# A change to a kernel

A Trainium2 kernel in raw Bass. Each change is traced through the code before it is run; then its result is given, and at the end why.

## The inputs

From the reference program:

~~~python
D_MODEL = 1024
BATCH = 1
SEQ = 512
DEPTH = 2
DEC_BATCH = 8
DEC_SEQ = 4
PAST_LEN = 4096
PAGE_SIZE = 128
N_MIXERS = 2
N_POOL_LAYERS = (DEPTH + N_MIXERS - 1) // N_MIXERS
N_LRU_LAYERS = DEPTH // N_MIXERS
POOL_GROUPS = 4
POOL_WINDOWS = (2, 4, 8, 16)
POOL_GW = D_MODEL // POOL_GROUPS
POOL_BUF = max(POOL_WINDOWS) - 1
LRU_WIDTH = D_MODEL
LRU_BLOCKS = 4
LRU_BW = LRU_WIDTH // LRU_BLOCKS
CONV_WIDTH = 4
LRU_C = 8.0
N_EXPERTS = 16
N_EXPERT_GROUPS = 4
EXPERTS_PER_GROUP = N_EXPERTS // N_EXPERT_GROUPS
TOP_K = 2
D_FF = 512
EPS = 1e-6
kernel_name = "hybrid_pool_rglru_shared_router_moe_adaln_step"
~~~

The reference program's inputs, by name, type and shape:

~~~text
x_prompt: float32 [1, 512, 1024]
x_sample: float32 [8, 4, 1024]
c_prompt: float32 [1, 1024]
c_sample: float32 [8, 1024]
state_pool_buf: float32 [1, 8, 15, 1024]
state_conv_buf: float32 [1, 8, 3, 1024]
state_lru_h: float32 [1, 8, 1024]
w_mod: float32 [2, 1024, 6144]
b_mod: float32 [2, 6144]
norm_g: float32 [2, 2, 1024]
pool_w: float32 [1, 4, 256, 256]
pool_scale: float32 [1, 1024]
lru_w_x: float32 [1, 1024, 1024]
lru_b_x: float32 [1, 1024]
lru_w_y: float32 [1, 1024, 1024]
lru_b_y: float32 [1, 1024]
conv_w: float32 [1, 4, 1024]
conv_b: float32 [1, 1024]
lru_w_a: float32 [1, 4, 256, 256]
lru_b_a: float32 [1, 1024]
lru_w_i: float32 [1, 4, 256, 256]
lru_b_i: float32 [1, 1024]
lru_lambda: float32 [1, 1024]
lru_w_out: float32 [1, 1024, 1024]
lru_b_out: float32 [1, 1024]
router_w: float32 [1024, 16]
router_b: float32 [16]
moe_w_gate: float32 [2, 16, 1024, 512]
moe_w_up: float32 [2, 16, 1024, 512]
moe_w_down: float32 [2, 16, 512, 1024]
final_g: float32 [1024]
~~~

## The kernel

This version passes the check below. Parts that the changes do not touch are left out, as marked.

~~~python
from contextlib import ExitStack
import concourse.bass as bass
from concourse import mybir
P = 128
ALU = mybir.AluOpType
ACT = mybir.ActivationFunctionType
F32 = mybir.dt.float32
BF16 = mybir.dt.bfloat16
I32 = mybir.dt.int32
AX = mybir.AxisListType.X
POOL_WINDOWS = (2, 4, 8, 16)
LRU_C = 8.0
EPS = 1e-6
BIG = 1e30
GELU = ACT.Gelu_apprx_tanh
def hybrid_trunk_kernel(nc, x_prompt, x_sample, c_prompt, c_sample, state_pool_buf, state_conv_buf, state_lru_h,
                        w_mod, b_mod, norm_g, pool_w, pool_scale, lru_w_x, lru_b_x, lru_w_y, lru_b_y,
                        conv_w, conv_b, lru_w_a, lru_b_a, lru_w_i, lru_b_i, lru_lambda, lru_w_out, lru_b_out,
                        router_w, router_b, moe_w_gate, moe_w_up, moe_w_down, final_g,
                        y_prompt, y_sample, new_pool_prompt, new_pool_sample, new_conv_prompt, new_conv_sample,
                        new_h_prompt, new_h_sample):
    _, S, D = x_prompt.shape
    NB, SS, _ = x_sample.shape
    NS = NB * SS
    T = S + NS
    DC = D // P
    NQ = 1 + NB
    DEPTH = w_mod.shape[0]
    NM = 6 * DC
    PB = state_pool_buf.shape[2]
    CW = conv_w.shape[1]
    CH = CW - 1
    NE, F = moe_w_gate.shape[1], moe_w_gate.shape[3]
    FC = F // P
    NG = 4
    EG = NE // NG
    HALF = 512
    H2 = T // 2
    HP = S - H2
    NT = (T + P - 1) // P
    TW = [min(P, T - j * P) for j in range(NT)]
    NPT = S // P
    NOV = (2 * T - NE) // P
    NL = NE + NOV
    RING = 6
    UNIT = DC * HALF
    assert UNIT == FC * D and D == 2 * HALF and S == HALF and F == HALF
    MOD_ROT = w_mod.shape[2] // HALF // RING
    NOWHERE = 4000
    with ExitStack() as ctx:
        def sb(name, shape, dt=F32):
            return ctx.enter_context(nc.sbuf_tensor(name, shape, dt))
        def sem(name):
            return ctx.enter_context(nc.semaphore(name))
        WORK = 18688
        ring = [sb(f"ring{i}", [P, UNIT]) for i in range(RING)]
        xT = sb("xT", [P, DC, T])
        hT = sb("hT", [P, DC, T])
# ... lines 59 to 65 left out
        VEC = ["norm_g0", "norm_g1", "norm_g2", "norm_g3", "pool_scale", "final_g", "b_x", "b_y",
# ... lines 67 to 102 left out
        bank = [ctx.enter_context(nc.psum_tensor(f"bank{i}", [P, HALF], F32)) for i in range(8)]
        def vec(name, c=None):
            n = VEC.index(name) if name in VEC else {"lam": len(VEC), "b_out": len(VEC) + 1}[name]
            return vecT[:, n * DC:(n + 1) * DC] if c is None else vecT[:, n * DC + c:n * DC + c + 1]
        def mrow_of(u):
            return (mrow_last if u >= (DEPTH * MOD_ROT - 1) * RING else mrow)[u % 2]
        def area(at, n):
            return work[:, at:at + n], at + n
# ... lines 111 to 176 left out
        NBLK, BW = lru_w_a.shape[1], lru_w_a.shape[2]
        BC = BW // P
# ... lines 179 to 185 left out
        def xcT_rows(n):
            return xcT.rearrange("p c t -> p (c t)")[:, n * D:(n + 1) * D]
        aT = hT
        h_rows = [nc.dram_tensor(f"h_rows{l}", [T, D], F32).ap() for l in range(DEPTH)]
        y_rows = [nc.dram_tensor(f"y_rows{l}", [2 * T, D], F32).ap() for l in range(DEPTH)]
        x_rows = nc.dram_tensor("x_rows", [T, D], F32).ap()
        gate_rows = nc.dram_tensor("gate_rows", [NS + 1, D], F32).ap()
# ... lines 193 to 195 left out
        act_step = sem("act_step")
        pool_step = sem("pool_step")
        in_loaded = sem("in_loaded")
        state_loaded = sem("state_loaded")
# ... lines 200 to 220 left out
        x_done = sem("x_done")
        x_out = sem("x_out")
        lru_used = sem("lru_used")
        conv_done = sem("conv_done")
        gates_done = sem("gates_done")
        a_ready = sem("a_ready")
        gates_read = sem("gates_read")
        mult_done = sem("mult_done")
        waits_seen = sem("waits_seen")
# ... lines 230 to 249 left out
        ROUTE = ["logits_done", "logits_out", "logits", "lmax", "ex", "count_in", "counts", "turn", "turn_out",
                 "rows_stored0", "rows_stored1", "places", "list_in", "list_out", "list_ready", "y_scaled",
                 "y_summed", "y_turned", "y_added"]
        TILE = ["toks_ready", "yrows_ready", "gathered0", "gathered1", "tx_done", "xe_copied", "g_done", "u_done", "silu_done",
# ... lines 254 to 259 left out
        def stage_end(eng, name):
            passed[name] += 1
            eng.drain().then_inc(gate_sem, 1)
            eng.wait_ge(gate_sem, 4 * passed[name])
        SMALL = ((b_mod.rearrange("l (r p) -> (l r) p", p=P), 0, 0), (norm_g.rearrange("l n (r p) -> (l n r) p", p=P), 1, 0),
# ... lines 265 to 267 left out
        N_SMALL = len(SMALL) + 2
        def param_groups():
            return [[(rows[0:DEPTH * NM, 0, :], 0)], [(rows[0:96, 1, :], 0)], [(rows[0:40, 2, :], 0)],
                    [(rows[0:NQ * DC, 3, :], 0)]]
        def state_groups():
            def cut(n, h, c):
                return st_rows[0:h, n, c * P:(c + 1) * P]
            return [[(cut(0, NB * PB, c), (c % 4) * NB * PB) for c in range(4 * g, 4 * g + 4)] for g in range(2)] + [
                [(cut(1, NB * CH, c), c * NB * CH) for c in range(DC)], [(cut(2, NB, c), c * NB) for c in range(DC)]]
        def x_groups():
            return [[(xtok[:, j, c * P:(c + 1) * P], j * P) for j in range(NPT)] for c in range(DC)] + [
                [(xtok_s[0:NS, c * P:(c + 1) * P], c * NS) for c in range(DC)]]
# ... lines 280 to 293 left out
            def load_mod(l, r, prev):
                src = w_mod[l].rearrange("(k p) n -> p k n", p=P)
                for s in range(RING):
                    wait_free(prev, s)
                    at = (r * RING + s) * HALF
                    sp.dma_start(ring[s][:, :].rearrange("p (k n) -> p k n", k=DC),
                                 src[:, :, at:at + HALF]).then_inc(slot_loaded[s], 16)
            def load_expert(l, e, b, loaded, wait):
                for part, w in enumerate((moe_w_gate, moe_w_up, moe_w_down)):
                    s = 3 * b + part
                    wait(s)
                    one = w[l][bass.ds(e, 1)]
                    src = one.rearrange("o (k p) n -> p (o k) n", p=P)
                    sp.dma_start(ring[s][:, :].rearrange("p (k n) -> p k n", k=src.shape[1]),
                                 src).then_inc(loaded(s), 16)
            def load_moe(l, prev):
                for b in range(2):
                    load_expert(l, b, b, lambda s: slot_loaded[s], lambda s: wait_free(prev, s))
                with sp.Fori(1, NE // 2) as it:
                    for b in range(2):
                        def used(s, b=b):
                            name, n = (("g_done", 1), ("u_done", 1), ("y_done", 2))[s % 3]
                            sp.wait_ge(ts[name], it * (2 * n) + n * (NE * l + b - 1))
                        load_expert(l, it * 2 + b, b, lambda s: slot_loaded[s], used)
            def load_overflow(l):
                sp.wait_ge(rt[l]["list_ready"], 2)
                n_ov = sp.value_load(ovinfo[0:1, NOV:NOV + 1], min_val=0, max_val=NOV)
                with sp.If(n_ov > 0):
                    sp.wait_ge(ts["y_done"], 2 * NE * (l + 1))
                    with sp.Fori(0, n_ov) as i:
                        e = sp.value_load(ovinfo[0:1, bass.ds(i, 1)], min_val=0, max_val=NE - 1)
                        load_expert(l, e, 0, lambda s: ov[l]["loaded"], lambda s: None)
                        sp.wait_ge(ov[l]["y_done"], (i + 1) * 2)
                        sp.sem_inc(waits_seen, 1)
            def load_lru(prev):
                for j in range(NT):
                    sp.wait_ge(y_loaded[j], 32)
                s = 0
                for w in (lru_w_x, lru_w_y, lru_w_out):
                    for half in range(2):
                        wait_free(prev, s)
                        sp.dma_start(ring[s][:, :].rearrange("p (k n) -> p k n", k=DC),
                                     w[0].rearrange("(k p) n -> p k n", p=P)[:, :, half * HALF:(half + 1) * HALF]
                                     ).then_inc(slot_loaded[s], 16)
                        s += 1
# ... lines 339 to 367 left out
        NORM_UNITS = [([(0, 1, 0)], [(0, 1, 1)]), ([(1, 0, 1)], [(1, 0, 2)]),
# ... lines 369 to 371 left out
        MOD_ROTS = [[0, 1], [2, MOE0_ROT + NE // 2]]
        LRU_ROT = MOD_ROTS[1][1] + 1
        MOE_ROT = [MOE0_ROT, LRU_ROT + 1]
        @block.tensor
        def _(pe):
            def turn_rows(groups, n):
                for parts in groups:
                    if n >= 4:
                        pe.wait_ge(turned_out, n - 3)
                    for src, col in parts:
                        w = src.shape[0]
                        last = pe.transpose(bank[n % 4][:, col:col + w], src, ident[0:w, 0:w])
                    last.then_inc(turned, 1)
                    n += 1
                return n
            def mod(l, r, ss=range(RING)):
                def turn(u):
                    pe.wait_ge(mrow_copied, u + 1)
                    for m in range(4):
                        at = ((u % RING) * 4 + m) * NQ
                        last = pe.transpose(bank[7][:, at:at + NQ], mrow_of(u)[:, m * P:(m + 1) * P], ident[0:NQ, 0:NQ])
                    return last
# ... lines 394 to 407 left out
                if s == RING - 1:
                    turn(u).then_inc(mod_done, 1)
            pe.wait_ge(pool_step, 3)
            pe.wait_ge(small_loaded, 16 * N_SMALL)
            n = turn_rows(param_groups(), 0)
# ... lines 413 to 419 left out
            def mean(n):
                for l, r, s in NORM_UNITS[n][0]:
                    mod(l, r, [s])
                pe.wait_ge(sq_summed, n + 1)
                for h in range(2):
                    pe.matmul(bank[h][:, 0:H2], mean_w[:, :], hT[:, 0, h * H2:(h + 1) * H2]).then_inc(mean_ready, 1)
                for l, r, s in NORM_UNITS[n][1]:
                    mod(l, r, [s])
            def tail(bk, srcs):
                for c in range(DC):
                    src = srcs(c)
                    w = src.shape[-1]
                    last = pe.transpose(bank[bk + c // 4][0:w, (c % 4) * P:(c % 4 + 1) * P], src, ident[:, :])
                last.then_inc(tail_turned, 1)
# ... lines 434 to 453 left out
            def tx(q, b, n, first, got):
                got(b)
                if not first:
                    pe.wait_ge(q["xe_copied"], n * 2)
                for c in range(DC):
                    last = pe.transpose(bank[4 + c // 4][:, (c % 4) * P:(c % 4 + 1) * P],
                                        xg[b][:, c * P:(c + 1) * P], ident[:, :])
                last.then_inc(q["tx_done"], 1)
# ... lines 462 to 473 left out
            def turn_hidden(q, b, n, first):
                pe.wait_ge(q["hid_done"], n + 1)
                if not first:
                    pe.wait_ge(q["ht_copied"], n * 2)
                for c in range(FC):
                    last = pe.transpose(bank[6 + c // 2][:, (c % 2) * P:(c % 2 + 1) * P], hid[b][:, c * P:(c + 1) * P],
                                        ident[:, :])
                last.then_inc(q["th_done"], 1)
# ... lines 482 to 492 left out
            def logits(l, h):
                for c in range(DC):
                    if h == 0:
                        pe.wait_ge(chunk_ready, l * DC + c + 1)
                    last = pe.matmul(bank[2 + h][0:NE, 0:H2], rw[:, c, :], hT[:, c, h * H2:(h + 1) * H2],
                                     start=(c == 0), stop=(c == DC - 1))
                if h == 1:
                    last.then_inc(rt[l]["logits_done"], 1)
# ... lines 501 to 519 left out
                def turn_x(js):
                    for j in js:
                        w = TW[j]
                        for half in range(2):
                            i = 2 * NT + 2 * j + half
                            pe.wait_ge(r["turn_out"], i - 1)
                            for c in range(4):
                                last = pe.transpose(bank[half][0:w, c * P:(c + 1) * P],
                                                    xT[:, 4 * half + c, j * P:j * P + w], ident[:, :])
                            last.then_inc(r["turn"], 1)
# ... lines 530 to 535 left out
                pe.wait_ge(r["count_in"], 1)
                for j in range(NT):
                    for i in range(j):
                        pe.matmul(bank[3][:, j * NE:(j + 1) * NE], ones_b[:, :], picks[:, i, :], start=(i == 0), stop=False)
                    pe.matmul(bank[3][:, j * NE:(j + 1) * NE], before_b[:, :], picks[:, j, :], start=(j == 0), stop=True)
                for i in range(NT):
                    last = pe.matmul(bank[3][:, NT * NE:(NT + 1) * NE], ones_b[:, :], picks[:, i, :],
                                     start=(i == 0), stop=(i == NT - 1))
                last.then_inc(r["counts"], 1)
                if l == 0:
                    mod(1, 0, [4])
                else:
                    turn_x(range(1, NT))
                pe.wait_ge(r["list_in"], 1)
                for i in range(2 * NT):
                    w = TW[i % NT]
                    last = pe.matmul(bank[2][:, 0:NL], place_1h[0:w, i, :], rowof[0:w, i, :],
                                     start=(i == 0), stop=(i == 2 * NT - 1))
                last.then_inc(r["list_out"], 1)
                if l == 0:
                    mod(1, 0, [5])
                stage_end(pe, "pe")
                rot0 = MOE_ROT[l]
                def step(it, b, first=False, last=False):
                    t = it * 2 + (b + NE * l)
                    nb, nit = 1 - b, it + b
                    def loaded(s):
                        pe.wait_ge(slot_loaded[s], (it + (rot0 + 1)) * 16)
                    def loaded_next(s):
                        pe.wait_ge(slot_loaded[s], (nit + (rot0 + 1)) * 16)
                    if not last:
                        tx(q, nb, t + 1, False,
                           lambda _: pe.wait_ge(q[f"gathered{nb}"], (nit + (l * (NE // 2) + 1)) * 16))
                    widen(q, 1, b, t, first, loaded, range(DC))
                    if not last:
                        widen(q, 0, nb, t + 1, False, loaded_next, range(DC // 2))
                    turn_hidden(q, b, t, first)
                    if not last:
                        widen(q, 0, nb, t + 1, False, loaded_next, range(DC // 2, DC))
                    down(q, b, t, first, loaded)
                tx(q, 0, l * NE, True, lambda _: pe.wait_ge(q["gathered0"], (l * (NE // 2) + 1) * 16))
                widen(q, 0, 0, l * NE, True, lambda s: pe.wait_ge(slot_loaded[s], (rot0 + 1) * 16), range(DC))
                step(0, 0, first=True)
                step(0, 1)
                with pe.Fori(1, NE // 2 - 1) as it:
                    step(it, 0)
                    step(it, 1)
                step(NE // 2 - 1, 0)
                step(NE // 2 - 1, 1, last=True)
                o = ov[l]
                n_ov = pe.value_load(ovinfo[0:1, NOV:NOV + 1], min_val=0, max_val=NOV)
                with pe.If(n_ov > 0):
                    with pe.Fori(0, n_ov) as i:
                        tx(o, 0, i, True, lambda _: pe.wait_ge(o["gathered0"], (i + 1) * 16))
                        for part in range(2):
                            widen(o, part, 0, i, True, lambda s: pe.wait_ge(o["loaded"], (i + 1) * 48), range(DC))
                        turn_hidden(o, 0, i, True)
                        down(o, 0, i, True, lambda s: None)
                if l == 0:
                    mod(1, 1, [0, 1])
                stage_end(pe, "pe")
                if l == 1:
                    return
                mod(1, 1, [2])
                for j in range(NT):
                    w = TW[j]
                    pe.wait_ge(r["y_summed"], j + 1)
                    if j >= 2:
                        pe.wait_ge(r["y_added"], j - 1)
                    for c in range(DC):
                        bk = 2 * (j % 2) + c // 4
                        last = pe.transpose(bank[bk][:, (c % 4) * P:(c % 4) * P + w],
                                            ysum_c[j % 2][0:w, c * P:(c + 1) * P], ident[0:w, 0:w])
                    last.then_inc(r["y_turned"], 1)
                stage_end(pe, "pe")
            def lru():
                for br in range(2):
                    for m in range(DC):
                        i = br * DC + m
                        s = 2 * br + m // 4
                        if m % 4 == 0:
                            pe.wait_ge(slot_loaded[s], 16 * (LRU_ROT + 1))
                        if i >= 2:
                            pe.wait_ge(x_out, i - 1)
                        w = ring[s][:, :].rearrange("p (k n) -> p k n", k=DC)[:, :, (m % 4) * P:(m % 4 + 1) * P]
                        for h in range(2):
                            for k in range(DC):
                                last = pe.matmul(bank[2 * (i % 2) + h][:, 0:H2], w[:, k, :], hT[:, k, h * H2:(h + 1) * H2],
                                                 start=(k == 0), stop=(k == DC - 1))
                        last.then_inc(x_done, 1)
                        if m % 4 == 3:
                            pe.drain().then_inc(lru_used, 1)
                pe.wait_ge(blocks_loaded, 32)
                pe.wait_ge(x_out, 2 * DC)
                pe.wait_ge(conv_done, 1)
                for g in range(NBLK):
                    for m in range(BC):
                        i = g * BC + m
                        if i >= 2:
                            pe.wait_ge(gates_read, i - 1)
                        for which in range(2):
                            for h in range(2):
                                for k in range(BC):
                                    last = pe.matmul(bank[4 * (i % 2) + 2 * which + h][:, 0:H2],
                                                     wai[:, which, g, k, m * P:(m + 1) * P],
                                                     xcT[:, BC * g + k, h * H2:(h + 1) * H2],
                                                     start=(k == 0), stop=(k == BC - 1))
                        last.then_inc(gates_done, 1)
                for s in (4, 5):
                    pe.wait_ge(slot_loaded[s], 16 * (LRU_ROT + 1))
                pe.wait_ge(gates_read, DC)
                def w_out(k, m):
                    return ring[4 + m // 4][:, :].rearrange("p (k n) -> p k n", k=DC)[:, k, (m % 4) * P:(m % 4 + 1) * P]
                for k in range(DC):
                    pe.wait_ge(z_ready, k + 1)
                    for m in range(DC):
                        ins = pe.matmul(bank[m][:, 0:H2], w_out(k, m), ybT[:, k, 0:H2], start=(k == 0), stop=(k == DC - 1))
                        if k == DC - 1:
                            ins.then_inc(o_done, 1)
                pe.wait_ge(z_ready, DC + 1)
                for m in range(DC):
                    pe.wait_ge(o_out, m + 1 if m < 4 else DC + m - 3)
                    for k in range(DC):
                        last = pe.matmul(bank[m % 4][:, 0:H2], w_out(k, m), ybT[:, k, H2:T], start=(k == 0), stop=(k == DC - 1))
                    last.then_inc(o_done, 1)
                    if m % 4 == 3:
                        pe.drain().then_inc(lru_used, 1)
                    if m == 5:
                        pe.wait_ge(tails_ready, 1)
                        tail(6, lambda c: conv_tail[:, c, :])
                        tail(4, lambda c: h_tail[:, c, :])
                stage_end(pe, "pe")
            mean(0)
            stage_end(pe, "pe")
            pool_mix()
            mean(1)
            logits(0, 0)
            stage_end(pe, "pe")
            moe(0)
            mean(2)
            stage_end(pe, "pe")
            lru()
            mean(3)
            logits(1, 0)
            stage_end(pe, "pe")
            moe(1)
        @block.scalar
        def _(act):
            n_own = [0]
            n_stored = [0]
            def own(ins):
                n_own[0] += 1
                ins.then_inc(act_step, 1)
                act.wait_ge(act_step, n_own[0])
            def store(dst, src):
                n_stored[0] += 16
                act.dma_start(dst, src).then_inc(stored, 16)
            for src, n, r in SMALL:
                if len(src.shape) == 2 and src.shape[1] != P:
                    src = src.rearrange("n (r p) -> (n r) p", p=P)
                act.dma_start(rows[r:r + src.shape[0], n, :], src).then_inc(small_loaded, 16)
            act.dma_start(rw[:, :, :], router_w.rearrange("(k p) e -> p k e", p=P)).then_inc(small_loaded, 16)
            act.dma_start(rb[:, :], router_b.partition_broadcast(P)).then_inc(small_loaded, 16)
            act.wait_ge(lam_exp, 1)
            act.activation(small2[:, DC:2 * DC], small2[:, 0:DC], ACT.Exp).then_inc(lam_exp, 1)
            act.wait_ge(turned_out, 4)
            act.activation(scT[:, :, :].rearrange("p c n -> p n c"), craw.rearrange("p (n c) -> p n c", n=NQ),
                           ACT.Silu).then_inc(silu_c, 1)
            act.dma_start(xtok, x_prompt[0].rearrange("(j p) d -> p j d", p=P)).then_inc(in_loaded, 16)
            act.dma_start(xtok_s[0:NS, :], x_sample.rearrange("b s d -> (b s) d")).then_inc(in_loaded, 16)
            act.dma_start(st_rows[0:NB * PB, 0, :], state_pool_buf[0].rearrange("b r d -> (b r) d")).then_inc(state_loaded, 16)
            act.dma_start(st_rows[0:NB * CH, 1, :], state_conv_buf[0].rearrange("b r d -> (b r) d")).then_inc(state_loaded, 16)
            act.dma_start(st_rows[0:NB, 2, :], state_lru_h[0]).then_inc(state_loaded, 16)
            def mod_rows(l, r, ss=range(RING)):
                for s in ss:
                    u = (l * MOD_ROT + r) * RING + s
                    act.wait_ge(mod_used, u + 1)
                    act.copy(mrow_of(u), bank[5 + u % 2][0:NQ, :]).then_inc(mrow_copied, 1)
            mod_rows(0, 0)
            stage_end(act, "act")
            act.dma_start(pw, pool_w[0].rearrange("g (k p) n -> p g k n", p=P)).then_inc(poolw_loaded, 16)
            def norm(n, layer, which):
                for c in range(DC):
                    act.activation(hT[:, c, :], xT[:, c, :], ACT.Square).then_inc(sq_ready, 1)
                for l, r, s in NORM_UNITS[n][0]:
                    mod_rows(l, r, [s])
                for h in range(2):
# ... lines 723 to 725 left out
                for c in range(DC):
                    act.wait_ge(normed, n * DC + c + 1)
                    ins = act.activation(hT[:, c, 0:S], hT[:, c, 0:S], ACT.Identity,
                                         scale=gainT[:, layer, which, c, 0:1], bias=shiftT[:, layer, which, c, 0:1])
                    if which == 1:
                        ins.then_inc(chunk_ready, 1)
                for l, r, s in NORM_UNITS[n][1]:
                    mod_rows(l, r, [s])
                act.wait_ge(stored, n_stored[0])
                stage_end(act, "act")
            def tail_rows_out(w0, stores, n, bk=4):
                act.wait_ge(tail_turned, n)
                for half in range(2):
                    ins = act.copy(w0[:, half * HALF:(half + 1) * HALF], bank[bk + half][0:w0.shape[0], :])
                own(ins)
                for dst, lo, hi in stores:
                    store(dst, w0[lo:hi, :])
            def pool_mix():
                tail_rows_out(tail_rows[0:PB, 0, :], [(new_pool_prompt[0, 0], 0, PB)], 1, 3)
                tail_rows_out(tail_rows[0:NS, 1, :],
                              [(new_pool_sample[0, b, PB - SS:PB, :], b * SS, (b + 1) * SS) for b in range(NB)], 2, 0)
                mod_rows(0, 1, range(2, RING))
                mod_rows(1, 0, [0])
                stage_end(act, "act")
# ... lines 750 to 764 left out
            def moe(l):
# ... lines 766 to 769 left out
                for j in range(NT):
# ... lines 771 to 776 left out
                    for half in range(2):
                        act.wait_ge(r["turn"], 2 * j + half + 1)
                        ins = act.copy(htok[j % 2][0:w, half * HALF:(half + 1) * HALF], bank[half][0:w, :])
                        ins.then_inc(r["turn_out"], 1)
                    act.wait_ge(r["turn_out"], 2 * j + 2)
                    act.dma_start(h_rows[l][j * P:j * P + w, :], htok[j % 2][0:w, :]).then_inc(r[f"rows_stored{j % 2}"], 16)
                if l == 0:
                    mod_rows(1, 0, range(3, RING))
                else:
                    act.wait_ge(tail_turned, 5)
                    for half in range(2):
                        ins = act.copy(gate_row[:, half * HALF:(half + 1) * HALF], bank[5 + half][0:NS + 1, :])
                    own(ins)
                    act.dma_start(gate_rows, gate_row).then_inc(gate_row_stored, 16)
                    for j in range(NT):
                        w = TW[j]
                        if j >= 2:
                            act.wait_ge(x_rows_stored[j % 2], 16 * (j // 2))
                        for half in range(2):
                            act.wait_ge(r["turn"], 2 * NT + 2 * j + half + 1)
                            act.copy(x_row[j % 2][0:w, half * HALF:(half + 1) * HALF], bank[half][0:w, :]
                                     ).then_inc(r["turn_out"], 1)
                        act.wait_ge(r["turn_out"], 2 * NT + 2 * j + 2)
                        act.dma_start(x_rows[j * P:j * P + w, :], x_row[j % 2][0:w, :]).then_inc(x_rows_stored[j % 2], 16)
                    act.wait_ge(gate_row_stored, 16)
                    for b in range(2):
                        act.wait_ge(x_rows_stored[b], 16 * ((NT + 1 - b) // 2))
                stage_end(act, "act")
                def xe_copy(q, b, n, used):
                    act.wait_ge(q["tx_done"], n + 1)
                    used()
                    act.copy(xe[b][:, 0:4, :], bank[4][:, :].rearrange("p (c t) -> p c t", c=4)).then_inc(q["xe_copied"], 1)
                def tile(q, b, n, first, x_next, ys_free):
                    act.wait_ge(q["g_done"], n + 1)
                    if not first:
                        act.wait_ge(q["hid_done"], n - 1)
                    act.activation(sg[b], bank[0][:, :], ACT.Silu).then_inc(q["silu_done"], 1)
                    x_next()
                    act.wait_ge(q["th_done"], n + 1)
                    if not first:
                        act.wait_ge(q["y_done"], n * 2 - 2)
                    act.copy(hidT[b][:, 0:2, :], bank[6][:, 0:2 * P].rearrange("p (c t) -> p c t", c=2)
                             ).then_inc(q["ht_copied"], 1)
                    act.wait_ge(q["y_done"], n * 2 + 1)
                    ys_free()
                    act.copy(ys[b][:, 0:HALF], bank[2][:, :]).then_inc(q["ys_copied"], 1)
                def step(it, b, first=False, last=False):
                    t = it * 2 + (b + NE * l)
                    nb = 1 - b
                    def x_next():
                        if not last:
                            xe_copy(q, nb, t + 1, lambda: None if first and b == 0 else act.wait_ge(q["u_done"], t))
                    tile(q, b, t, first, x_next,
                         lambda: None if first else act.wait_ge(q[f"scattered{b}"], it * 16 + l * (NE * 8)))
                xe_copy(q, 0, NE * l, lambda: None)
                step(0, 0, first=True)
                step(0, 1, first=True)
                with act.Fori(1, NE // 2 - 1) as it:
                    step(it, 0)
                    step(it, 1)
                step(NE // 2 - 1, 0)
                step(NE // 2 - 1, 1, last=True)
                o = ov[l]
                n_ov = act.value_load(ovinfo[0:1, NOV:NOV + 1], min_val=0, max_val=NOV)
                with act.If(n_ov > 0):
                    with act.Fori(0, n_ov) as i:
                        xe_copy(o, 0, i, lambda: None)
                        tile(o, 0, i, True, lambda: None, lambda: None)
                if l == 0:
                    mod_rows(1, 1, [0, 1])
                stage_end(act, "act")
                for j in range(NT):
                    w = TW[j]
                    for k in range(2):
                        act.dma_start(yl[j][k][0:w, :], y_rows[l][k * T + j * P:k * T + j * P + w, :]
                                      ).then_inc(y_loaded[j], 16)
                if l == 1:
                    last_rows(r)
                    return
                mod_rows(1, 1, [2])
                for j in range(NT):
                    w = TW[j]
                    act.wait_ge(y_loaded[j], 32 * (l + 1))
                    if j >= 2:
                        act.wait_ge(r["y_turned"], j - 1)
                    act.activation(ysum_c[j % 2][0:w, :], yl[j][0][0:w, :], ACT.Copy,
                                   scale=wts[0:w, 0, j:j + 1]).then_inc(r["y_scaled"], 1)
                stage_end(act, "act")
            def lru():
                for br in range(2):
                    for m in range(DC):
                        i = br * DC + m
                        act.wait_ge(x_done, i + 1)
                        b0, b1 = bank[2 * (i % 2)], bank[2 * (i % 2) + 1]
                        if br == 0:
                            b_x = vec("b_x", m)
                            act.activation(xb[:, m, CH:CH + H2], b0[:, 0:H2], ACT.Identity, bias=b_x)
                            act.activation(xb[:, m, CH + H2:CH + S], b1[:, 0:HP], ACT.Identity, bias=b_x)
                            act.activation(xbs[:, m, :, CH:CH + SS], b1[:, HP:H2].rearrange("p (b s) -> p b s", b=NB),
                                           ACT.Identity, bias=b_x).then_inc(x_out, 1)
                        else:
                            act.activation(ybT[:, m, 0:H2], b0[:, 0:H2], GELU, bias=vec("b_y", m))
                            act.activation(ybT[:, m, H2:T], b1[:, 0:H2], GELU, bias=vec("b_y", m)).then_inc(x_out, 1)
                for i in range(DC):
                    act.wait_ge(gates_done, i + 1)
                    if i >= 2:
                        act.wait_ge(mult_done, i - 1)
                    a = aT[:, i, :]
                    for h in range(2):
                        at = slice(h * H2, (h + 1) * H2)
                        act.activation(a[:, at], bank[4 * (i % 2) + h][:, 0:H2], ACT.Tanh, scale=0.5,
                                       bias=half_b[:, 0, i:i + 1])
                        ins = act.activation(tanh_i[i % 2][:, at], bank[4 * (i % 2) + 2 + h][:, 0:H2], ACT.Tanh, scale=0.5,
                                             bias=half_b[:, 1, i:i + 1])
                    ins.then_inc(gates_read, 1)
                    act.wait_ge(gates_read, i + 1)
                    act.activation(e2[:, i, :], a, ACT.Exp, scale=kdec[:, 1, i:i + 1], bias=kdec[:, 1, i:i + 1])
                    act.activation(a, a, ACT.Exp, scale=kdec[:, 0, i:i + 1], bias=kdec[:, 0, i:i + 1]).then_inc(a_ready, 1)
                for i in range(DC):
                    act.wait_ge(power_ready, i + 1)
                    act.activation(e2[:, i, :], e2[:, i, :], ACT.Sqrt, bias=consts[:, 1:2]).then_inc(root_ready, 1)
                for i in range(2 * DC):
                    h, m = i // DC, i % DC
                    act.wait_ge(o_done, i + 1)
                    if i >= 2:
                        act.wait_ge(o_added, i - 1)
                    src = bank[m] if h == 0 else bank[m % 4]
                    n = (H2, HP)[h]
                    ins = act.activation(tanh_i[i % 2][:, 0:n], src[:, 0:n], ACT.Identity, scale=gateT[:, 1, 0, m, 0:1],
                                         bias=gbT[:, m, 0:1])
                    if h == 1:
                        ins = act.copy(small2[:, m * NS:(m + 1) * NS], src[:, HP:H2])
                    ins.then_inc(o_out, 1)
                    if i == DC + 5:
                        tail_rows_out(xcT_rows(0)[0:CH * NQ, :],
                                      [(new_conv_prompt[0, 0], 0, CH),
                                       (new_conv_sample[0].rearrange("b r d -> (b r) d"), CH, CH * NQ)], 3, 6)
                        tail_rows_out(xcT_rows(1)[0:NQ, :], [(new_h_prompt[0], 0, 1), (new_h_sample[0], 1, NQ)], 4, 4)
                stage_end(act, "act")
            norm(0, 0, 0)
            pool_mix()
            norm(1, 0, 1)
            moe(0)
            act.dma_start(wai[:, 0], lru_w_a[0].rearrange("g (k p) n -> p g k n", p=P)).then_inc(blocks_loaded, 16)
            act.dma_start(wai[:, 1], lru_w_i[0].rearrange("g (k p) n -> p g k n", p=P)).then_inc(blocks_loaded, 16)
            norm(2, 1, 0)
            lru()
            norm(3, 1, 1)
            moe(1)
        @block.vector
        def _(dve):
            n_own = [0]
            def own(ins):
                n_own[0] += 1
                ins.then_inc(vec_step, 1)
                dve.wait_ge(vec_step, n_own[0])
            def tt(out, a, b, op):
                own(dve.tensor_tensor(out, a, b, op))
            def spread(a, n):
                return a.unsqueeze(len(a.shape)).to_broadcast(list(a.shape) + [n])
            dve.memset(mean_w[:, :], 1.0 / D)
            dve.memset(ones_b[:, :], 1.0)
            dve.memset(consts[:, 0:1], EPS)
            dve.memset(consts[:, 1:2], 0.25)
            own(dve.memset(valid[:, :], 1.0))
            n = 0
            def out_copy(dst, src):
                dve.tensor_copy(dst, src).then_inc(turned_out, 1)
            dve.wait_ge(turned, 1)
            out_copy(bmodT[:, :], bank[0][:, 0:DEPTH * NM])
            dve.wait_ge(turned, 2)
            out_copy(vecT[:, 0:96], bank[1][:, 0:96])
            dve.wait_ge(turned, 3)
            out_copy(vecT[:, 96:136], bank[2][:, 0:40])
            dve.wait_ge(turned, 4)
            out_copy(craw, bank[3][:, 0:NQ * DC])
            dve.wait_ge(turned_out, 4)
            lam = vec("lam")
            k0, k1 = kdec[:, 0, :], kdec[:, 1, :]
            z, z2 = small[:, 0:DC], small[:, DC:2 * DC]
            own(dve.tensor_scalar(z, lam, -1.0, None, ALU.mult))
            tt(z, z, lam, ALU.min)
            dve.tensor_copy(small2[:, 0:DC], z).then_inc(lam_exp, 1)
            dve.wait_ge(lam_exp, 2)
            own(dve.tensor_scalar(z2, small2[:, DC:2 * DC], 2.0, None, ALU.add))
            own(dve.reciprocal(z2, z2))
            tt(z, small2[:, DC:2 * DC], z2, ALU.mult)
            tt(z2, z, z, ALU.mult)
            own(dve.tensor_scalar(k0, z2, 1.0 / 19, 1.0 / 17, ALU.mult, ALU.add))
            for d in (15, 13, 11, 9, 7, 5, 3, 1):
                tt(k0, k0, z2, ALU.mult)
                own(dve.tensor_scalar(k0, k0, 1.0 / d, None, ALU.add))
            tt(k0, k0, z, ALU.mult)
            own(dve.tensor_scalar(z2, lam, -1.0, 0.0, ALU.mult, ALU.max))
            own(dve.scalar_tensor_tensor(k0, k0, 2.0, z2, ALU.mult, ALU.add))
            own(dve.tensor_scalar(k0, k0, -LRU_C / 2, None, ALU.mult))
            dve.tensor_scalar(k1, k0, 2.0, None, ALU.mult)
            dve.tensor_scalar(half_b[:, 0, :], vec("b_a"), 0.5, None, ALU.mult)
            dve.tensor_scalar(half_b[:, 1, :], vec("b_i"), 0.5, None, ALU.mult)
            dve.wait_ge(pool_step, 5)
            own(dve.tensor_copy(invcnt[:, :], iota_e[:, 0:16]))
            own(dve.tensor_scalar(invcnt[:, :], invcnt[:, :], 1.0, None, ALU.add))
            own(dve.reciprocal(invcnt[:, :], invcnt[:, :]))
            def mod_out(l, r):
                n = l * MOD_ROT + r
                m0, m1 = r * RING * 4, (r + 1) * RING * 4
                dve.wait_ge(mod_done, n + 1)
                dve.tensor_tensor(modT[:, m0:m1, :], bank[7][:, 0:RING * 4 * NQ].rearrange("p (m n) -> p m n", n=NQ),
                                  spread(bmodT[:, l * NM + m0:l * NM + m1], NQ), ALU.add).then_inc(mod_evicted, 1)
                dve.wait_ge(mod_evicted, n + 1)
# ... lines 987 to 1012 left out
            def seqs(a):
                return a.rearrange("p c (b s) -> p c b s", b=NB)
# ... lines 1015 to 1034 left out
            def add_samples(src, layer, which):
                t = small[:, :].rearrange("p (c t) -> p c t", c=DC)
                tt(seqs(t), seqs(src), spread(gateT[:, layer, which, :, 1:NQ], SS), ALU.mult)
                tt(xT[:, :, S:T], xT[:, :, S:T], t, ALU.add)
# ... lines 1039 to 1072 left out
            def first_max(out, vals, n, shape):
                rows_n = shape
                top = tmp_b[:, 0:rows_n]
                own(dve.tensor_reduce(top, vals, AX, ALU.max))
                tt(out, vals, spread(top, n), ALU.is_ge)
                it = iota_e[:, 0:n].unsqueeze(1).to_broadcast([P, rows_n, n])
                own(dve.scalar_tensor_tensor(out, out, -64.0, it, ALU.mult, ALU.add))
                own(dve.tensor_reduce(top, out, AX, ALU.min))
                tt(out, out, spread(top, n), ALU.is_equal)
# ... lines 1082 to 1098 left out
            def moe(l):
# ... lines 1100 to 1187 left out
                def xe_copy(q, b, n, used):
                    dve.wait_ge(q["tx_done"], n + 1)
                    used()
                    dve.tensor_copy(xe[b][:, 4:8, :], bank[5][:, :].rearrange("p (c t) -> p c t", c=4)
                                    ).then_inc(q["xe_copied"], 1)
# ... lines 1193 to 1207 left out
                def step(it, b, first=False, last=False):
                    t = it * 2 + (b + NE * l)
                    nb = 1 - b
                    def x_next():
                        if not last:
                            xe_copy(q, nb, t + 1, lambda: None if first and b == 0 else dve.wait_ge(q["u_done"], t))
                    tile(q, b, t, first, x_next,
                         lambda: None if first else dve.wait_ge(q[f"scattered{b}"], it * 16 + l * (NE * 8)))
# ... lines 1216 to 1233 left out
                def add_tile(j):
# ... lines 1235 to 1237 left out
                    if w == P:
                        for c in range(DC):
                            ins = dve.scalar_tensor_tensor(xT[:, c, j * P:(j + 1) * P], bks[c // 4][:, c % 4, :],
                                                           gateT[:, l, 1, c, 0:1], xT[:, c, j * P:(j + 1) * P],
                                                           ALU.mult, ALU.add)
                        ins.then_inc(r["y_added"], 1)
                    else:
                        s2 = small2[:, :].rearrange("p (c t) -> p c t", c=DC)
# ... lines 1246 to 1249 left out
                    w = TW[j]
                    dve.wait_ge(r["y_scaled"], j + 1)
                    dve.scalar_tensor_tensor(ysum_c[j % 2][0:w, :], yl[j][1][0:w, :], wts[0:w, 1, j:j + 1],
                                             ysum_c[j % 2][0:w, :], ALU.mult, ALU.add).then_inc(r["y_summed"], 1)
                    if j >= 1:
                        add_tile(j - 1)
                add_tile(NT - 1)
                stage_end(dve, "dve")
            def lru():
                xs = [small[:, :].rearrange("p (c t) -> p c t", c=DC), small2[:, :].rearrange("p (c t) -> p c t", c=DC)]
                dve.memset(xb[:, :, 0:CH], 0.0)
                own(dve.tensor_copy(xbs[:, :, :, 0:CH], convT[:, :, :].rearrange("p c (b r) -> p c b r", b=NB)))
                for m in range(DC):
                    dve.wait_ge(x_out, m + 1)
                    own(dve.tensor_scalar(xcT[:, m, 0:S], xb[:, m, 0:S], vec("cw0", m), vec("conv_b", m), ALU.mult, ALU.add))
                    for k in range(1, CW):
                        ins = dve.scalar_tensor_tensor(xcT[:, m, 0:S], xb[:, m, k:k + S], vec(f"cw{k}", m),
                                                       xcT[:, m, 0:S], ALU.mult, ALU.add)
                        own(ins)
                xc_s = seqs(xcT[:, :, S:T])
                t_s = seqs(xs[0])
                tt(xc_s, xbs[:, :, :, 0:SS], spread(spread(vec("cw0"), NB), SS), ALU.mult)
                for k in range(1, CW):
                    tt(t_s, xbs[:, :, :, k:k + SS], spread(spread(vec(f"cw{k}"), NB), SS), ALU.mult)
                    tt(xc_s, xc_s, t_s, ALU.add)
                tt(xcT[:, :, S:T], xcT[:, :, S:T], spread(vec("conv_b"), NS), ALU.add)
                own(dve.tensor_copy(conv_tail[:, :, 0:CH], xb[:, :, S:S + CH]))
                own(dve.tensor_copy(conv_tail[:, :, CH:CH * NQ].rearrange("p c (b r) -> p c b r", b=NB),
                                    xbs[:, :, :, SS:SS + CH]))
                dve.drain().then_inc(conv_done, 1)
                for i in range(DC):
                    g = i // BC
                    dve.wait_ge(gates_done, BC * (g + 1))
                    dve.wait_ge(gates_read, i + 1)
                    dve.scalar_tensor_tensor(xcT[:, i, :], tanh_i[i % 2], 1.0, xcT[:, i, :], ALU.add, ALU.mult
                                             ).then_inc(mult_done, 1)
                    dve.wait_ge(a_ready, i + 1)
                    dve.tensor_scalar(e2[:, i, :], e2[:, i, :], 1.0, -0.25, ALU.min, ALU.mult).then_inc(power_ready, 1)
                dve.wait_ge(mult_done, DC)
                for i in range(DC):
                    dve.wait_ge(root_ready, i + 1)
                    own(dve.memset(e2[:, i, 0:1], 0.5))
                    tt(xcT[:, i, :], xcT[:, i, :], e2[:, i, :], ALU.mult)
                    own(dve.tensor_tensor_scan(e2[:, i, 0:S], aT[:, i, 0:S], xcT[:, i, 0:S], 0.0, ALU.mult, ALU.add))
                    own(dve.tensor_copy(h_tail[:, i, 0:1], e2[:, i, S - 1:S]))
                    dve.wait_ge(x_out, DC + i + 1)
                    dve.tensor_tensor(ybT[:, i, 0:S], e2[:, i, 0:S], ybT[:, i, 0:S], ALU.mult).then_inc(z_ready, 1)
                a_s, b_s = seqs(aT[:, :, S:T]), seqs(xcT[:, :, S:T])
                prev = h0T[:, :, :]
                for s in range(SS):
                    cur = seqs(xs[1])[:, :, :, s]
                    tt(cur, a_s[:, :, :, s], prev, ALU.mult)
                    tt(cur, cur, b_s[:, :, :, s], ALU.add)
                    prev = cur
                own(dve.tensor_copy(h_tail[:, :, 1:NQ], prev))
                dve.tensor_tensor(ybT[:, :, S:T], xs[1], ybT[:, :, S:T], ALU.mult).then_inc(z_ready, 1)
                dve.drain().then_inc(tails_ready, 1)
                for i in range(2 * DC):
                    h, m = i // DC, i % DC
                    at = slice(h * H2, min(S, (h + 1) * H2))
                    dve.wait_ge(o_out, i + 1)
                    dve.tensor_tensor(xT[:, m, at], xT[:, m, at], tanh_i[i % 2][:, 0:at.stop - at.start], ALU.add
                                      ).then_inc(o_added, 1)
                add_samples(xs[1], 1, 0)
                tt(seqs(xT[:, :, S:T]), seqs(xT[:, :, S:T]), spread(gbT[:, :, 1:NQ], SS), ALU.add)
                stage_end(dve, "dve")
            norm(0, 0, 0)
            pool_mix()
            norm(1, 0, 1)
            moe(0)
            norm(2, 1, 0)
            lru()
            norm(3, 1, 1)
            moe(1)
        @block.gpsimd
        def _(pool):
            def own(ins, sem_=pool_step):
                own.n += 1
                ins.then_inc(pool_step, 1)
                pool.wait_ge(pool_step, own.n)
            own.n = 0
            own(pool.memset(ident[:, :], 0.0))
            own(pool.affine_select(ident[:, :], ident[:, :], [[-1, P]], ALU.not_equal, 1.0, base=0, channel_multiplier=1))
            own(pool.memset(before_b[:, :], 1.0))
            own(pool.affine_select(before_b[:, :], before_b[:, :], [[1, P]], ALU.is_gt, 0.0, base=0, channel_multiplier=-1))
            own(pool.iota(iota_e[:, :], [[1, NE]], base=0, channel_multiplier=0, allow_small_or_imprecise_dtypes=True))
            own(pool.iota(row_number[:, 0:NT], [[P, NT]], base=1, channel_multiplier=1, allow_small_or_imprecise_dtypes=True))
            own(pool.iota(row_number[:, NT:2 * NT], [[P, NT]], base=T + 1, channel_multiplier=1,
                          allow_small_or_imprecise_dtypes=True))
            own(pool.iota(tile_at[:, :], [[P, NL + 1]], base=0, channel_multiplier=0, allow_small_or_imprecise_dtypes=True))
            pool.wait_ge(vec_step, 1)
            own(pool.affine_select(valid[:, :], valid[:, :], [[-P, NT]], ALU.is_gt, 0.0, base=T, channel_multiplier=-1))
            stage_end(pool, "pool")
            def moe(l):
                r, q = rt[l], ts
                pool.iota(place_row, [[1, P]], base=-P, channel_multiplier=0,
                          allow_small_or_imprecise_dtypes=True).then_inc(r["places"], 1)
                for b in range(2):
                    own(pool.memset(xg[b], 0.0))
                pool.wait_ge(r["list_ready"], 1)
                for b in range(2):
                    pool.wait_ge(r[f"rows_stored{b}"], 16 * ((NT + 1 - b) // 2))
                def gather(q, b, n, t):
                    pool.tensor_copy(toks[b][:, :], tokl[:, bass.ds(t, 1)]).then_inc(q["toks_ready"], 1)
                    pool.wait_ge(q["toks_ready"], n + 1)
                    pool.sem_inc(waits_seen, 1)
                    pool.indirect_dma_start(xg[b], None, h_rows[l], bass.IndirectOffsetOnAxis(toks[b][:, :], 0),
                                            bounds_check=T - 1, oob_is_err=False).then_inc(q[f"gathered{b}"], 16)
                def scatter(q, b, n, t):
                    pool.tensor_copy(yrows[b][:, :], yrow[:, bass.ds(t, 1)]).then_inc(q["yrows_ready"], 1)
                    pool.wait_ge(q["yrows_ready"], n + 1)
                    pool.wait_ge(q["ys_copied"], n * 2 + 2)
                    pool.sem_inc(waits_seen, 1)
                    pool.indirect_dma_start(y_rows[l], bass.IndirectOffsetOnAxis(yrows[b][:, :], 0), ys[b], None,
                                            bounds_check=2 * T - 1, oob_is_err=False).then_inc(q[f"scattered{b}"], 16)
                def step(it, b, first=False, last=False):
                    t = it * 2 + b
                    n = it * 2 + (b + NE * l)
                    if not last:
                        pool.wait_ge(q["tx_done"], n + 1)
                        gather(q, b, n + 2, t + 2)
                    if not first:
                        pool.wait_ge(q[f"scattered{b}"], it * 16 + l * (NE * 8))
                    scatter(q, b, n, t)
                gather(q, 0, NE * l, 0)
                gather(q, 1, NE * l + 1, 1)
                stage_end(pool, "pool")
                step(0, 0, first=True)
                step(0, 1, first=True)
                with pool.Fori(1, NE // 2 - 1) as it:
                    step(it, 0)
                    step(it, 1)
                step(NE // 2 - 1, 0, last=True)
                step(NE // 2 - 1, 1, last=True)
                for b in range(2):
                    pool.wait_ge(q[f"scattered{b}"], (l + 1) * (NE * 8))
                o = ov[l]
                n_ov = pool.value_load(ovinfo[0:1, NOV:NOV + 1], min_val=0, max_val=NOV)
                with pool.If(n_ov > 0):
                    with pool.Fori(0, n_ov) as i:
                        gather(o, 0, i, i + NE)
                        scatter(o, 0, i, i + NE)
                        pool.wait_ge(o["scattered0"], (i + 1) * 16)
                stage_end(pool, "pool")
                if l == 0:
                    stage_end(pool, "pool")
                    return
                pool.wait_ge(last_loaded, 16 * 5)
                for j in range(NT):
                    w = TW[j]
                    pool.wait_ge(r["y_summed"], j + 1)
                    pool.tensor_tensor(yl[j][0][0:w, :], yl[j][0][0:w, :], gate_last[j][0:w, :], ALU.mult
                                       ).then_inc(last_gated, 1)
# ... lines 1403 to 1410 left out
_INS = ['x_prompt', 'x_sample', 'c_prompt', 'c_sample', 'state_pool_buf', 'state_conv_buf', 'state_lru_h',
# ... lines 1412 to 1414 left out
_OUTS = [(1, 512, 1024), (8, 4, 1024), (1, 1, 15, 1024), (1, 8, 15, 1024), (1, 1, 3, 1024), (1, 8, 3, 1024),
         (1, 1, 1024), (1, 8, 1024)]
def kernel(**inputs):
# ... lines 1418 to 1423 left out
    for name in _INS:
        a = _np.ascontiguousarray(inputs[name])
        arrays[f"in_{name}_dram"] = a
        args.append(nc.dram_tensor(f"in_{name}_dram", a.shape, _mybir.dt.from_np(a.dtype), kind="ExternalInput").ap())
    for i, shape in enumerate(_OUTS):
        args.append(nc.dram_tensor(f"out_{i}_dram", shape, _mybir.dt.float32, kind="ExternalOutput").ap())
# ... lines 1430 to 1433 left out
~~~

## The check

Each version is built for the chip and then run in the instruction-level simulator with its race detector on. The run must end, and the outputs must be finite and agree with the reference within bounds. A version can fail by a data race, a semaphore race, a deadlock, NaN or inf, wrong values, a read of memory that it has not written, or a refusal by the build. The simulator fills memory that was never written with NaN and refuses most reads of bytes that still belong to an earlier tile.

## Change 1, to the kernel above

~~~diff
--- before.py
+++ after.py
@@ -609,10 +609,9 @@
                     last.then_inc(r["y_turned"], 1)
                 stage_end(pe, "pe")
             def lru():
-                for br in range(2):
-                    for m in range(DC):
-                        i = br * DC + m
-                        s = 2 * br + m // 4
+                def branches(chunks):
+                    for i in chunks:
+                        m, s = i % DC, i // 4
                         if m % 4 == 0:
                             pe.wait_ge(slot_loaded[s], 16 * (LRU_ROT + 1))
                         if i >= 2:
@@ -625,8 +624,9 @@
                         last.then_inc(x_done, 1)
                         if m % 4 == 3:
                             pe.drain().then_inc(lru_used, 1)
+                branches(range(3 * DC // 2))
                 pe.wait_ge(blocks_loaded, 32)
-                pe.wait_ge(x_out, 2 * DC)
+                pe.wait_ge(x_out, 3 * DC // 2)
                 pe.wait_ge(conv_done, 1)
                 for g in range(NBLK):
                     for m in range(BC):
@@ -641,9 +641,11 @@
                                                      xcT[:, BC * g + k, h * H2:(h + 1) * H2],
                                                      start=(k == 0), stop=(k == BC - 1))
                         last.then_inc(gates_done, 1)
+                pe.wait_ge(gates_read, DC)
+                branches(range(3 * DC // 2, 2 * DC))
                 for s in (4, 5):
                     pe.wait_ge(slot_loaded[s], 16 * (LRU_ROT + 1))
-                pe.wait_ge(gates_read, DC)
+                pe.wait_ge(x_out, 2 * DC)
                 def w_out(k, m):
                     return ring[4 + m // 4][:, :].rearrange("p (k n) -> p k n", k=DC)[:, k, (m % 4) * P:(m % 4 + 1) * P]
                 for k in range(DC):
@@ -863,9 +865,9 @@
                                    scale=wts[0:w, 0, j:j + 1]).then_inc(r["y_scaled"], 1)
                 stage_end(act, "act")
             def lru():
-                for br in range(2):
-                    for m in range(DC):
-                        i = br * DC + m
+                def branches(chunks):
+                    for i in chunks:
+                        br, m = i // DC, i % DC
                         act.wait_ge(x_done, i + 1)
                         b0, b1 = bank[2 * (i % 2)], bank[2 * (i % 2) + 1]
                         if br == 0:
@@ -877,6 +879,7 @@
                         else:
                             act.activation(ybT[:, m, 0:H2], b0[:, 0:H2], GELU, bias=vec("b_y", m))
                             act.activation(ybT[:, m, H2:T], b1[:, 0:H2], GELU, bias=vec("b_y", m)).then_inc(x_out, 1)
+                branches(range(3 * DC // 2))
                 for i in range(DC):
                     act.wait_ge(gates_done, i + 1)
                     if i >= 2:
@@ -895,6 +898,7 @@
                 for i in range(DC):
                     act.wait_ge(power_ready, i + 1)
                     act.activation(e2[:, i, :], e2[:, i, :], ACT.Sqrt, bias=consts[:, 1:2]).then_inc(root_ready, 1)
+                branches(range(3 * DC // 2, 2 * DC))
                 for i in range(2 * DC):
                     h, m = i // DC, i % DC
                     act.wait_ge(o_done, i + 1)
~~~

### Trace

1. The hunks in order, with DC = 8, S = 512, T = 544, H2 = 272, HP = 240.
 - PE `lru`, first hunk: the two nested loops become `branches(chunks)`, with `m, s = i % DC, i // 4`. It touches ring slots 0 to 3, `hT`, banks 0 to 3, `slot_loaded`, `x_out`, `x_done`, `lru_used`.
 - PE second hunk: `branches(range(12))` runs, then the wait on `x_out` becomes 12 in place of 16.
 - PE third hunk: after the gate matmuls, `gates_read` >= 8 is awaited, `branches(range(12, 16))` runs, then the waits on slots 4 and 5 and on `x_out` >= 16.
 - ACT first hunk: the same function form, `br, m = i // DC, i % DC`.
 - ACT second and third hunks: chunks 0 to 11 come before the gate loop, chunks 12 to 15 after the `Sqrt` loop. They touch banks 0 to 3, `xb`, `xbs`, `ybT`, `vecT`, `x_done`, `x_out`.

2. Index arithmetic. The old slot was `2 * br + m // 4`. For i = 0, 7, 8, 11, 12, 15 it gives 0, 1, 2, 2, 3, 3, and `i // 4` gives the same. `m % 4 == 0` falls at i = 0, 4, 8, 12, so each slot wait stands before the slot's first use. The `lru_used` increments still come for slots 0, 1, 2, 3 and then twice in the output phase. Same numbers, same order.

3. Can the moved chunks deadlock? PE at i = 12 needs `x_out` >= 11, already met by the wait for 12. At i = 14 it needs 13, which ACT gives for chunk 12. ACT reaches chunk 12 after eight `Sqrt`, each needing `power_ready` i+1. DVE gives `power_ready` after `gates_read` and `a_ready`, both from the earlier ACT gate loop. None of these depends on chunks 12 to 15. DVE's scan loop waits for `x_out` >= `DC + i + 1`: 9 to 12 for i = 0 to 3 are met already, and 13 for i = 4 comes after all the square roots, which need nothing from that DVE loop. There is no cycle.

4. PSUM banks. Chunk 12 uses `bank[0]` and `bank[1]`, chunk 13 banks 2 and 3. Gate chunk 6 last used banks 0 to 3 and gate chunk 7 banks 4 to 7. `pe.wait_ge(gates_read, DC)` stands before the moved call, and the increment rides on ACT's last bank read of each gate chunk. The output matmuls then write banks 0 to 7 after `pe.wait_ge(x_out, 2 * DC)`, so ACT has read chunks 14 and 15 by then. Gate chunk 0 writes banks 0 to 3 after `x_out` >= 12, which covers chunks 10 and 11. The banks are ordered.

5. The conv and `ybT`. `conv_done` needs `x_out` up to 8, given by the first call. DVE multiplies `ybT[:, i, 0:S]` only after `x_out` >= 9 + i, and the sample columns come after i = 7, so after 16. ACT writes each `ybT` chunk before its increment. Whether `ybT` overlaps another buffer lies in left-out lines; nothing is guessed there.

6. The moving operand of the moved matmuls is `hT[:, k, h * H2:(h + 1) * H2]` for k = 0 to 7. Is `hT` still the normalised input at that place? The setup has `aT = hT`. ACT's gate loop takes `a = aT[:, i, :]` and writes it three times per i: `Tanh` into both halves from the banks, then `act.activation(a, a, ACT.Exp, ...).then_inc(a_ready, 1)`. So chunk i of `hT` is replaced by the decay factor during the gate phase. In the earlier order all sixteen branch chunks were multiplied before PE issued any gate matmul, and ACT's first `Tanh` waited for `gates_done` >= 1, which closed those reads. In the new order chunks 12 to 15 read `hT` after all eight gate chunks have been through the two `Tanh`. The buffer holds a, not h.

7. Is the read at least ordered with those writes? For the last gate chunk, i = 7, ACT runs:
 - two `Tanh` pairs, the last with `ins.then_inc(gates_read, 1)`, raising it to 8;
 - `act.wait_ge(gates_read, i + 1)`;
 - the `Exp` into `e2[:, 7, :]`;
 - the `Exp` from `a` to `a`, that is a write of `hT[:, 7, :]`, incrementing `a_ready` to 8.

 PE passes `gates_read` >= 8 right when the third item starts. Its next waits are `slot_loaded[3]`, raised by a DMA that does not depend on ACT's last `Exp`, and `x_out` >= 11, met long before. It then runs chunk 12, reading `hT[:, 7, :]` at k = 7 in both halves. No PE instruction waits on `a_ready`, and before that `Exp` ACT waits for nothing that PE issues after the gate matmuls. The two engines have their own streams and meet only through semaphores, as the Trainium skill's architecture page states, so this read and this write are unordered.

8. Could a later wait order the pair? At i = 14 PE waits for `x_out` >= 13, which comes after ACT's `Exp` and `Sqrt` in program order. That covers chunks 14 and 15 only; chunks 12 and 13 have already read. ACT's wait on `x_done` >= 13 also comes after the `Exp` in its stream. The pair stays open on every schedule.

9. The values, were the race absent: `ybT` chunks 4 to 7 would be GELU of the y weights applied to a, a finite but wrong branch that goes through `w_out` into `xT` and the outputs. Tanh, exp and gelu of bounded numbers give no evident NaN. No new operand kind, shape or space appears, so the printed lines show no reason for the build to refuse.

10. Weighing. Two faults share one cause, the alias `aT = hT`. The wrong values would be seen only on comparing the outputs. The unordered `Exp` write of `hT[:, 7, :]` against PE's matmul reads of chunks 12 and 13 is met in the run itself, with the race detector on, and no schedule closes it. The forecast is a data race first, with wrong values behind it.

Verdict before the run: it fails with a data race (chance of passing: 2 in 100).

### Result

The version failed with a data race.

~~~text
RaceCondition: Single-core race (core 0)
READ(hT) without proper synchronization with prior op WRITE(hT) which is Activation instruction #294, but this READ is only synchronized with Activation instructions through #292.
Prior Instruction I-3024 : ACT Activation out=[dt.float32@hT_set+3808:[[4352, 128], [1, 544]]] in=[dt.float32@hT_set+3808:[[4352, 128], [1, 544]], dt.float32@kdec_set+7:[[16, 128], [1, 1]], dt.float32@kdec_set+7:[[16, 128], [1, 1]], 0] func=ActivationFunctionType.Exp  update:S[a_ready]++1
Current Instruction I-1717 :  PE Matmult out=[dt.float32@bank0_set:[[512, 128], [1, 272]]] in=[dt.float32@hT_set+3808:[[4352, 128], [1, 272]], dt.float32@ring3_set+3584:[[4096, 128], [1, 128]]] start_tensor_calc=False stop_tensor_calc=True tile_size=(128, 128) tile_position=(0, 0) 
~~~

## Trying a fix

Steps 6 and 7 found this fault: hT_set+3808 is 7 * 544, chunk 7 of `aT = hT`. I-3024 is ACT's in-place `Exp`; I-1717, into `bank0`, is chunk 12's k = 7 matmul. The repair must keep every write of `aT` behind `x_done` 16, holding the first `Tanh` results in `e2` meanwhile.

~~~diff
--- before.py
+++ after.py
@@ -885,5 +885,5 @@
                     if i >= 2:
                         act.wait_ge(mult_done, i - 1)
-                    a = aT[:, i, :]
+                    a = e2[:, i, :]
                     for h in range(2):
                         at = slice(h * H2, (h + 1) * H2)
@@ -893,11 +893,13 @@
                                              bias=half_b[:, 1, i:i + 1])
                     ins.then_inc(gates_read, 1)
-                    act.wait_ge(gates_read, i + 1)
-                    act.activation(e2[:, i, :], a, ACT.Exp, scale=kdec[:, 1, i:i + 1], bias=kdec[:, 1, i:i + 1])
-                    act.activation(a, a, ACT.Exp, scale=kdec[:, 0, i:i + 1], bias=kdec[:, 0, i:i + 1]).then_inc(a_ready, 1)
+                branches(range(3 * DC // 2, 2 * DC))
+                act.wait_ge(gates_read, DC)
+                for i in range(DC):
+                    act.activation(aT[:, i, :], e2[:, i, :], ACT.Exp, scale=kdec[:, 0, i:i + 1], bias=kdec[:, 0, i:i + 1])
+                    act.activation(e2[:, i, :], e2[:, i, :], ACT.Exp, scale=kdec[:, 1, i:i + 1],
+                                   bias=kdec[:, 1, i:i + 1]).then_inc(a_ready, 1)
                 for i in range(DC):
                     act.wait_ge(power_ready, i + 1)
                     act.activation(e2[:, i, :], e2[:, i, :], ACT.Sqrt, bias=consts[:, 1:2]).then_inc(root_ready, 1)
-                branches(range(3 * DC // 2, 2 * DC))
                 for i in range(2 * DC):
                     h, m = i // DC, i % DC
@@ -1288,4 +1290,5 @@
                     dve.scalar_tensor_tensor(xcT[:, i, :], tanh_i[i % 2], 1.0, xcT[:, i, :], ALU.add, ALU.mult
                                              ).then_inc(mult_done, 1)
+                for i in range(DC):
                     dve.wait_ge(a_ready, i + 1)
                     dve.tensor_scalar(e2[:, i, :], e2[:, i, :], 1.0, -0.25, ALU.min, ALU.mult).then_inc(power_ready, 1)
~~~

ACT writes `aT` only after its wait for `x_done` 16, so chunks 12 to 15 read the normalised input and both race and wrong values go. `e2` is read after `gates_read` 8. The new deadlock risk, DVE holding `mult_done` while it waits for `a_ready`, is removed by splitting its loop. No buffer is added. What remains is the left-out layout and dtype of `e2`; it likely suits the `Tanh` values, being written at nearly the same place before. Chance of passing: 88 in 100.

The patched version passed the check.

The run confirms that no race is left on `hT` and that the outputs agree; it was not run on a chip. The patch cures the fault and keeps the four chunks after the gates; on ACT they now stand before the `Exp` and `Sqrt` loops, where change 1 had them after. It gives up the overlap of ACT's two `Exp` and DVE's power step with the gate matmuls. "must keep every write of `aT` behind `x_done` 16" is too strong: a separate buffer for `aT` would also do, if there were room for it. That the layout and dtype of `e2` suit the `Tanh` values was a guess at left-out lines; the hunks were not tested singly.

## Why change 1 failed

A write that replaces a buffer's contents must be ordered after the last read of the old contents, across engines by a semaphore, and a semaphore does not cover writes issued after the instruction that increments it. The rule comes from the code and the message; the Trainium skill's architecture page adds that engines meet only through semaphores. Before the change all sixteen branch chunks preceded the gate matmuls, so ACT's wait for `gates_done` closed their reads.

A chip would be harmed: even with the pair ordered, chunks 12 to 15 would multiply overwritten `hT` (not run).

The trace in hindsight. The forecast was right. Step 7 decided it, and step 6 had found the alias behind it.

The result agrees with step 8 for the printed read. The message does not test the `ybT` placement of step 5, which rests on left-out lines; the patched version, which still writes `ybT` chunks 4 to 7 after the gate matmuls, passed. The wrong values of step 9 follow from the code but were not run; the patched version does not have them, since its branch reads all come before the first `Exp` into `aT`, while the `Tanh` results wait in `e2`.

To carry over. When matmuls are moved past another phase, look up every alias of their operands (here `aT = hT`) and check that no engine overwrites the buffer in that phase; a semaphore raised by an earlier instruction does not cover later writes on the same engine.
